# A change to a kernel

A Trainium2 kernel in raw Bass for eight cores. Each change is traced through the code before it is run; then its result is given, and at the end why.

## The inputs

From the reference program:

~~~python
D_MODEL = 2048
BATCH = 4
SEQ = 2048
DEPTH = 1
HEAD_DIM = 64
N_Q_HEADS = 16
N_KV_HEADS = 2
GQA_GROUP = N_Q_HEADS // N_KV_HEADS
ATTN_WIDTH = N_Q_HEADS * HEAD_DIM
KV_WIDTH = N_KV_HEADS * HEAD_DIM
WINDOW = 128
BLOCK = 128
MIX_WIDTH = D_MODEL
CONV_WIDTH = MIX_WIDTH - ATTN_WIDTH
CONV_KERNEL = 31
IN_WIDTH = ATTN_WIDTH + 2 * KV_WIDTH + 2 * CONV_WIDTH
D_FF = 5632
LN_EPS = 1e-5
DEEPNORM_ALPHA = (2.0 * DEPTH) ** 0.25
DEEPNORM_BETA = (8.0 * DEPTH) ** -0.25
ATTN_SCALE = 1.0 / math.sqrt(HEAD_DIM)
def setup_inputs(seed: int = 0) -> dict:
    key = jax.random.key(seed)
    ks = jax.random.split(key, 24)
    L = DEPTH
    nrm = lambda k, shape, s: jax.random.normal(k, shape, jnp.float32) * s
    gain = lambda k, n: 1.0 + nrm(k, (L, n), 0.02)
    return {
        "x": nrm(ks[0], (BATCH, SEQ, D_MODEL), 1.0),
        "ffn1_w_gate": nrm(ks[1], (L, D_MODEL, D_FF), D_MODEL ** -0.5),
        "ffn1_w_up": nrm(ks[2], (L, D_MODEL, D_FF), D_MODEL ** -0.5),
        "ffn1_w_down": nrm(ks[3], (L, D_FF, D_MODEL), D_FF ** -0.5 * DEEPNORM_BETA),
        "ln1_g": gain(ks[4], D_MODEL),
        "ln1_b": nrm(ks[5], (L, D_MODEL), 0.02),
        "w_in": nrm(ks[6], (L, D_MODEL, IN_WIDTH), D_MODEL ** -0.5),
        "b_in": nrm(ks[7], (L, IN_WIDTH), 0.02),
        "attn_sinks": nrm(ks[8], (L, N_Q_HEADS), 0.5),
        "conv_dw_w": nrm(ks[9], (L, CONV_KERNEL, CONV_WIDTH), CONV_KERNEL ** -0.5),
        "conv_dw_b": nrm(ks[10], (L, CONV_WIDTH), 0.02),
        "conv_ln_g": gain(ks[11], CONV_WIDTH),
        "conv_ln_b": nrm(ks[12], (L, CONV_WIDTH), 0.02),
        "w_out": nrm(ks[13], (L, MIX_WIDTH, D_MODEL), MIX_WIDTH ** -0.5 * DEEPNORM_BETA),
        "b_out": nrm(ks[14], (L, D_MODEL), 0.02),
        "ln2_g": gain(ks[15], D_MODEL),
        "ln2_b": nrm(ks[16], (L, D_MODEL), 0.02),
        "ffn2_w_gate": nrm(ks[17], (L, D_MODEL, D_FF), D_MODEL ** -0.5),
        "ffn2_w_up": nrm(ks[18], (L, D_MODEL, D_FF), D_MODEL ** -0.5),
        "ffn2_w_down": nrm(ks[19], (L, D_FF, D_MODEL), D_FF ** -0.5 * DEEPNORM_BETA),
        "ln3_g": gain(ks[20], D_MODEL),
        "ln3_b": nrm(ks[21], (L, D_MODEL), 0.02),
    }
~~~

## The kernel

This version passes the check below. Parts that the changes do not touch are left out, as marked.

~~~python
from contextlib import ExitStack
import numpy as np
import concourse.bass as bass
import concourse.mybir as mybir
from concourse.bass_utils import run_bass_kernel_spmd
F32 = mybir.dt.float32
BF16 = mybir.dt.bfloat16
AF = mybir.ActivationFunctionType
ALU = mybir.AluOpType
AX = mybir.AxisListType
D = 2048
DFF = 5632
NFC = DFF // 128
KC = D // 128
T = 1152
TOWN = 1024
ALPHA = 2.0 ** 0.25
EPS = 1e-5
EPSA = EPS / ALPHA ** 2
NEG = -30000.0
FB = 11
NFB = NFC // FB
NW = 8
G3 = [(0, 384), (384, 384), (768, 384)]
G2 = [(128, 512), (640, 512)]
GQ = [(128, 256), (384, 384), (768, 384)]
GV = [(96, 352), (448, 352), (800, 352)]
TILES = {1: list(range(9)), 2: list(range(1, 9))}
C_LN1G, C_LN1B, C_LN2G, C_LN2B = 0, 16, 32, 48
C_BIN = 64
C_CW = 90
C_CB = 346
C_CLG = 354
C_CLB = 362
C_SINK = 370
C_FLAG = 386
NCOL = 387
D_NSINK, D_HBG, D_EPS, D_EPSA = 0, 16, 24, 25
NCOL2 = 26
V_G1, V_B1, V_BO, V_G2, V_B2, V_G3, V_B3 = range(7)
NB = 32
NTG = 8
HS = 4 * (NTG - 1) + 1024
SA, SB, PO, PT = 4, 5, 6, 7
class Mem:
    def __init__(self, nc, stack):
        self.nc = nc
        self.stack = stack
        self.sems = {}
    def sb(self, name, shape, dt):
        return self.stack.enter_context(self.nc.sbuf_tensor(name, shape, dt))
    def sem(self, name):
        if name not in self.sems:
            self.sems[name] = self.stack.enter_context(self.nc.semaphore(name))
        return self.sems[name]
def rs(i):
    return (i + 8) % 9
def places(order):
    return {key: i for i, key in enumerate(order)}
def ffn_groups(f):
    return G3 if f == 1 else G2
def pair_order(f):
    if f == 1:
        first = [(0, 0), (1, 0), (0, 1), (1, 1), (2, 0), (2, 1), (0, 2), (1, 2), (2, 2)]
        nfirst = 3
    else:
        first = [(0, 0), (1, 0), (0, 1), (1, 1)]
        nfirst = 2
    ng = len(ffn_groups(f))
    out = [(0, c, g) for c, g in first]
    out += [(0, c, g) for c in range(nfirst, FB) for g in range(ng)]
    return out + [(fb, c, g) for fb in range(1, NFB) for c in range(FB) for g in range(ng)]
def down_order(f, fb):
    if fb < NFB - 1:
        return [(dq, i) for dq in range(4) for i in TILES[f]]
    if f == 1:
        return [(dq, i) for dq in range(2) for i in TILES[f]] + [(dq, i) for i in TILES[f] for dq in (2, 3)]
    return [(dq, i) for i in TILES[f] for dq in range(4)]
def kvq_order():
    return [(u, g) for g in range(3) for u in range(6)] + [(u, g) for u in range(6, 10) for g in range(3)]
PAIRS = {f: pair_order(f) for f in (1, 2)}
PAIR_AT = {f: places(PAIRS[f]) for f in (1, 2)}
DOWN = {(f, fb): down_order(f, fb) for f in (1, 2) for fb in range(NFB)}
DOWN_AT = {key: places(DOWN[key]) for key in DOWN}
OUT = [(dq, i) for dq in range(4) for i in TILES[2]]
OUT_BANK = [4, 5, 6, 7, 2, 3, 0, 1] + [j % 4 for j in range(8, 32)]
OUT_FREE = [0] * 8 + [max(q for q in range(j) if OUT_BANK[q] == OUT_BANK[j]) + 1 for j in range(8, 32)]
KVQ = kvq_order()
KVQ_AT = places(KVQ)
def mix_order():
    out = []
    for cc in range(8):
        for gi in range(3):
            out.append(("in", cc, gi))
            if gi == 1 and cc > 0:
                out.append(("conv", cc - 1, 0))
    return out + [("conv", 7, 0)]
MIX = mix_order()
MIX_AT = places(MIX)
PARKED = [5, 6, 7, 8]
AFF1 = PARKED + [1, 2, 3, 4]
LAG = 2
def n_down(f, fb):
    return fb * 4 * len(TILES[f])
def last_bank(pos):
    return 4 + pos if pos < 2 else (pos - 2) % 4
def down_slot(f, it):
    if f == 1 and it == 15:
        return 2, 1
    if f == 2 and it >= 14:
        return it - 12, 1
    return it % 2, it // 2 + 1
N_GU = 2 * NFC
W_KVQ = N_GU
W_CONV = W_KVQ + 10
W_OUT = W_CONV + 16
W_F2 = W_OUT + 16
N_W = W_F2 + N_GU
def w_done(w):
    if w < N_GU or w >= W_F2:
        f, v = (1, w) if w < N_GU else (2, w - W_F2)
        fb, c = divmod(v // 2, FB)
        at = PAIR_AT[f][(fb, c, len(ffn_groups(f)) - 1)]
        return ("pe_gate%d" if v % 2 == 0 else "pe_up%d") % f, at + 1
    if w < W_CONV:
        return "pe_kvq", KVQ_AT[(w - W_KVQ, 2)] + 1
    if w < W_OUT:
        v = w - W_CONV
        return ("pe_ca" if v % 2 == 0 else "pe_cg"), (v // 2 + 1) * 3
    return "pe_out", 8 * ((w - W_OUT) // 4 + 1)
def w_wait(e, m, w):
    e.wait_ge(m.sem("w%d" % (w % NW)), 16 * (w // NW + 1))
def pe_unit(e, m, w, out, src, signal):
    for k in range(KC):
        mm = e.matmul(out, m.wring[:, w % NW, k, :], src(k), start=(k == 0), stop=(k == KC - 1))
    mm.then_inc(signal, 1)
def pe_tiles_normal(e, m, ln, n):
    e.wait_ge(m.sem("act_xb" + ln), 8 * n)
    e.wait_ge(m.sem("dve_xb" + ln), 8 * n)
def pe_turn(e, m, ln, n):
    if ln == "1" and n == 0:
        e.wait_ge(m.sem("idb"), 16)
    e.wait_ge(m.sem("act_tn" + ln), n + 1)
    for b in range(2):
        if n > 0:
            e.wait_ge(m.sem(("act_xb" if b == 0 else "dve_xb") + ln), 8 * n)
        for k in range(8):
            mm = e.transpose(m.psb[b][:, k * 128:(k + 1) * 128],
                             m.tn[:, n % 2, (8 * b + k) * 128:(8 * b + k + 1) * 128], m.idb[:, 0:128])
        mm.then_inc(m.sem("pe_tr" + ln), 1)
def pe_pair(e, m, f, i):
    fb, c, g = PAIRS[f][i]
    t0, n = ffn_groups(f)[g]
    wg = (0 if f == 1 else W_F2) + 2 * (fb * FB + c)
    if i >= 2:
        e.wait_ge(m.sem("dve_h%d" % f), i - 1)
    if g == 0:
        w_wait(e, m, wg)
    if f == 1 and fb == 0 and c == 0:
        for k in range(KC):
            if k % 4 == 0:
                e.wait_ge(m.sem("x%d_%d" % (g, k // 4)), 16)
            mm = e.matmul(m.ps[2 * (i % 2)][:, 0:n], m.wring[:, wg % NW, k, :], m.xb[:, k, t0:t0 + n],
                          start=(k == 0), stop=(k == KC - 1))
        mm.then_inc(m.sem("pe_gate1"), 1)
    else:
        if f == 2 and fb == 0 and c == 0:
            pe_tiles_normal(e, m, "2", 4 * (g + 1))
        pe_unit(e, m, wg, m.ps[2 * (i % 2)][:, 0:n], lambda k: m.xb[:, k, t0:t0 + n], m.sem("pe_gate%d" % f))
    if g == 0:
        w_wait(e, m, wg + 1)
    pe_unit(e, m, wg + 1, m.ps[2 * (i % 2) + 1][:, 0:n], lambda k: m.xb[:, k, t0:t0 + n], m.sem("pe_up%d" % f))
def pe_down(e, m, f, fb, dq, i, bank):
    slot = down_slot(f, fb * 4 + dq)[0]
    for c in range(FB):
        mm = e.matmul(m.ps[bank][:, :], m.hT[:, c, i * 128:(i + 1) * 128], m.dslot[slot][:, c, :],
                      start=(c == 0), stop=(c == FB - 1))
    mm.then_inc(m.sem("pe_dn%d" % f), 1)
def pe_ffn(e, m, f):
    i = 2 if f == 2 else 0
    for fb in range(NFB):
        while i < len(PAIRS[f]) and PAIRS[f][i][0] == fb:
            pe_pair(e, m, f, i)
            i += 1
        base = n_down(f, fb)
        for pos, (dq, tile) in enumerate(DOWN[(f, fb)]):
            d = base + pos
            if dq == 0:
                g = tile // 3 if f == 1 else (tile - 1) // 4
                e.wait_ge(m.sem("dve_h%d" % f), PAIR_AT[f][(fb, FB - 1, g)] + 1)
            if tile == TILES[f][0]:
                slot, times = down_slot(f, fb * 4 + dq)
                e.wait_ge(m.sem("d%d_%d" % (f, slot)), 16 * times)
            if fb < NFB - 1:
                if d >= 2:
                    e.wait_ge(m.sem("dve_r%d" % f), d - 1)
                pe_down(e, m, f, fb, dq, tile, 4 + d % 2)
            else:
                if pos == 2:
                    e.wait_ge(m.sem("dve_h%d" % f), i)
                if pos < 2:
                    e.wait_ge(m.sem("dve_r%d" % f), base)
                elif pos >= 6:
                    e.wait_ge(m.sem("dve_r%d" % f), d - 3)
                pe_down(e, m, f, fb, dq, tile, last_bank(pos))
                if f == 1 and dq == 3 and tile >= LAG:
                    pe_turn(e, m, "1", tile - LAG)
def pe_attn(e, m, it):
    t = it + 3
    if 0 <= t < NB:
        b, i = t // 8, 1 + t % 8
        if t >= 1:
            e.wait_ge(m.sem("dve_s"), 2 * t)
        for a in range(2):
            for half in range(2):
                mm = e.matmul(m.ps[SA if half == 0 else SB][:, a * 256:(a + 1) * 256],
                              m.qT[half * 64:(half + 1) * 64, 2 * b + a, (i - 1) * 128:i * 128],
                              m.kT[half * 64:(half + 1) * 64, (i - 1) * 128:(i + 1) * 128],
                              start=True, stop=True)
                if a == 1:
                    mm.then_inc(m.sem("pe_s"), 1)
    t = it + 1
    if 0 <= t < NB:
        e.wait_ge(m.sem("act_e"), t + 1)
        if t >= 1:
            e.wait_ge(m.sem("act_pT"), t)
        for p in range(4):
            for blk in range(2):
                mm = e.transpose(m.psb[1][:, (p * 2 + blk) * 128:(p * 2 + blk + 1) * 128],
                                 m.e_buf[:, t % 2, p, blk * 128:(blk + 1) * 128], m.idb[:, 0:128])
        mm.then_inc(m.sem("pe_pT"), 1)
    t = it
    if 0 <= t < NB:
        i = 1 + t % 8
        e.wait_ge(m.sem("act_pT"), t + 1)
        if t >= 1:
            e.wait_ge(m.sem("dve_ao"), t)
        if t >= 2:
            e.wait_ge(m.sem("act_ao"), t // 2)
        for p in range(4):
            for blk in range(2):
                mm = e.matmul(m.ps[PO][:, p * 64:(p + 1) * 64], m.pT[:, t % 2, p * 2 + blk, :],
                              m.vv[:, i - 1 + blk, (p // 2) * 64:(p // 2 + 1) * 64],
                              start=(blk == 0), stop=(blk == 1))
        mm.then_inc(m.sem("pe_po"), 1)
def pe_attn_tail(e, m, it):
    t = it - 1
    if 0 <= t < NB and t % 2 == 1:
        e.wait_ge(m.sem("dve_ao"), t + 1)
        for c in range(2):
            for blk in range(2):
                mm = e.transpose(m.psb[0][:, 512 + (c * 2 + blk) * 128:512 + (c * 2 + blk + 1) * 128],
                                 m.ao[:, (t // 2) % 2, blk, c * 128:(c + 1) * 128], m.idb[:, 0:128])
        mm.then_inc(m.sem("pe_ao"), 1)
def pe_mix_free(e, m, n):
    if n < 2:
        return
    kind, cc, gi = MIX[n - 2]
    if kind == "in":
        e.wait_ge(m.sem("dve_glu"), 3 * cc + gi + 1)
    else:
        e.wait_ge(m.sem("act_cv"), 4 * (cc + 1))
def pe_in(e, m, cc, gi, it):
    n = MIX_AT[("in", cc, gi)]
    t0, size = GV[gi]
    wa = W_CONV + 2 * cc
    pe_mix_free(e, m, n)
    if gi == 0:
        w_wait(e, m, wa)
    pe_unit(e, m, wa, m.ps[2 * (n % 2)][:, 0:size], lambda k: m.xb[:, k, t0:t0 + size], m.sem("pe_ca"))
    pe_attn_tail(e, m, it)
    if gi == 0:
        w_wait(e, m, wa + 1)
    pe_unit(e, m, wa + 1, m.ps[2 * (n % 2) + 1][:, 0:size], lambda k: m.xb[:, k, t0:t0 + size], m.sem("pe_cg"))
def pe_conv(e, m, cc, it):
    n = MIX_AT[("conv", cc, 0)]
    pe_mix_free(e, m, n)
    if cc < 7:
        e.wait_ge(m.sem("hs"), 64 * (cc + 1))
    e.wait_ge(m.sem("dve_dg"), cc + 1)
    hs = m.hs if cc < 7 else m.hs7
    for gi in range(2):
        if cc == 7:
            e.wait_ge(m.sem("hs7_%d" % gi), 64)
        for j in range(NTG):
            for q in range(4):
                mm = e.matmul(m.ps[2 * (n % 2) + gi][32 * q:32 * (q + 1), 0:512], m.dg[:, cc % 2, q * NTG + j, :],
                              hs[:, q, 4 * j + gi * 512:4 * j + gi * 512 + 512],
                              start=(j == 0), stop=(j == NTG - 1))
        mm.then_inc(m.sem("pe_cv"), 1)
        if gi == 0:
            pe_attn_tail(e, m, it)
def pe_program(e, m):
    pe_ffn(e, m, 1)
    pe_turn(e, m, "1", 7)
    it = -3
    for j, (u, g) in enumerate(KVQ):
        w = W_KVQ + u
        t0, n = (G3 if u < 2 else GQ)[g]
        if g == 0:
            w_wait(e, m, w)
        if u == 0:
            pe_tiles_normal(e, m, "1", 3 * (g + 1))
        if j >= 4:
            e.wait_ge(m.sem("act_kvq"), j - 3)
        else:
            e.wait_ge(m.sem("dve_r1"), n_down(1, NFB) - 3 + j)
        pe_unit(e, m, w, m.ps[(j + 2) % 4][:, 0:n], lambda k: m.xb[:, k, t0:t0 + n], m.sem("pe_kvq"))
        if j == 1:
            pe_turn(e, m, "1", 8)
        if j == 17:
            e.wait_ge(m.sem("act_kvq"), KVQ_AT[(1, 2)] + 1)
            pe_tiles_normal(e, m, "1", 9)
            for i in range(8):
                mm = e.transpose(m.psb[1][:, i * 128:(i + 1) * 128], m.vT[:, i * 128:(i + 1) * 128], m.idb[:, 0:128])
            mm.then_inc(m.sem("pe_v"), 1)
            e.transpose(m.psb[0][:, 0:128], m.vT[:, 1024:1152], m.idb[:, 0:128]).then_inc(m.sem("pe_v"), 1)
        if j >= 18 and j % 2 == 1:
            if j == 19:
                e.wait_ge(m.sem("act_kvq"), 18)
            if j == 21:
                e.wait_ge(m.sem("dve_v"), 2)
            pe_attn_tail(e, m, it)
            pe_attn(e, m, it)
            it += 1
    e.wait_ge(m.sem("act_kvq"), len(KVQ))
    for n in range(len(MIX) - 1):
        kind, cc, gi = MIX[n]
        if kind == "in":
            pe_in(e, m, cc, gi, it)
        else:
            pe_conv(e, m, cc, it)
        pe_attn(e, m, it)
        it += 1
    def half(j, lo, hi):
        dq, i = OUT[j]
        t0 = (i - 1) * 128
        for k in range(lo, hi):
            src = m.qT[:, k, t0:t0 + 128] if k < 8 else m.hall[:, k - 8, t0:t0 + 128]
            w = m.wout_at(dq, k)
            mm = e.matmul(m.ps[OUT_BANK[j]][:, :], src, w, start=(k == 0), stop=(k == KC - 1))
        return mm
    e.wait_ge(m.sem("act_ao"), NB // 2)
    w_wait(e, m, W_OUT)
# ... lines 345 to 359 left out
    e.wait_ge(m.sem("dve_s2c"), 14)
    e.matmul(m.ps[1][:], m.avgC[:], m.S2c[:, 512:1024], start=True, stop=True).then_inc(m.sem("pe_stc"), 1)
    w_wait(e, m, W_OUT + 2)
    w_wait(e, m, W_OUT + 3)
    e.wait_ge(m.sem("dve_nmrc"), 2)
    half(6, 0, 8)
    half(7, 0, 8)
    for g in range(2):
        for k in range(8, KC):
            e.wait_ge(m.sem("act_co"), g * 8 + k - 7)
            for j in range(4 * g, 4 * g + 4):
                mm = half(j, k, k + 1)
                if k == KC - 1:
                    mm.then_inc(m.sem("pe_out"), 1)
    for j in range(8, len(OUT)):
        dq, i = OUT[j]
        if i == 1:
            for kq in range(4):
                w_wait(e, m, W_OUT + 4 * dq + kq)
        e.wait_ge(m.sem("dve_o"), OUT_FREE[j])
        half(j, 0, KC).then_inc(m.sem("pe_out"), 1)
        if dq == 3 and i - 1 >= LAG:
            pe_turn(e, m, "2", i - 1 - LAG)
    pe_turn(e, m, "2", 6)
    e.wait_ge(m.sem("dve_o"), 30)
    pe_pair(e, m, 2, 0)
    pe_turn(e, m, "2", 7)
    e.wait_ge(m.sem("dve_o"), 32)
    pe_pair(e, m, 2, 1)
    pe_ffn(e, m, 2)
def act_std(e, m, ln, i, value, sign=1.0):
    e.wait_ge(m.sem("dve_st" + ln), value)
    e.activation(m.st[:, i, 2:3], m.st[:, i, 1:2], AF.Sqrt, bias=m.cst2[:, D_EPSA:D_EPSA + 1],
                 scale=sign).then_inc(m.sem("act_std" + ln), 1)
def act_tn(e, m, ln, n):
    i = n if ln == "1" else n + 1
    e.wait_ge(m.sem("dve_st" + ln), 3 * (n + 1))
    if n >= 2:
        e.wait_ge(m.sem("pe_tr" + ln), 2 * (n - 1))
    e.activation(m.tn[:, n % 2, :], m.r[:, rs(i), :], AF.Identity, bias=m.st[:, i, 3:4],
                 scale=m.st[:, i, 2:3]).then_inc(m.sem("act_tn" + ln), 1)
def act_xb(e, m, ln, n):
    i = n if ln == "1" else n + 1
    gc, bc = (C_LN1G, C_LN1B) if ln == "1" else (C_LN2G, C_LN2B)
    e.wait_ge(m.sem("pe_tr" + ln), 2 * n + 1)
    for k in range(8):
        e.activation(m.xb[:, k, i * 128:(i + 1) * 128], m.psb[0][:, k * 128:(k + 1) * 128], AF.Identity,
                     bias=m.cst[:, bc + k:bc + k + 1],
                     scale=m.cst[:, gc + k:gc + k + 1]).then_inc(m.sem("act_xb" + ln), 1)
def act_silu(e, m, f, i):
    fb, c, g = PAIRS[f][i]
    n = ffn_groups(f)[g][1]
    e.wait_ge(m.sem("pe_gate%d" % f), i + 1)
    if i >= 2:
        e.wait_ge(m.sem("dve_h%d" % f), i - 1)
    e.activation(m.sil[:, i % 2, 0:n], m.ps[2 * (i % 2)][:, 0:n], AF.Silu).then_inc(m.sem("act_sil%d" % f), 1)
def act_kvq(e, m, j):
    u, g = KVQ[j]
    t0, n = (G3 if u < 2 else GQ)[g]
    out = m.kT[:, t0:t0 + n] if u == 0 else m.vT[:, t0:t0 + n] if u == 1 else m.qT[:, u - 2, t0 - 128:t0 - 128 + n]
    col = C_BIN + (8 if u == 0 else 9 if u == 1 else u - 2)
    e.wait_ge(m.sem("pe_kvq"), j + 1)
    e.activation(out, m.ps[(j + 2) % 4][:, 0:n], AF.Identity, bias=m.cst[:, col:col + 1],
                 scale=1.0).then_inc(m.sem("act_kvq"), 1)
def act_attn(e, m, it):
    t = it + 2
    if 0 <= t < NB:
        sv = m.stt[:, t % 4, :]
        e.wait_ge(m.sem("dve_sm"), 4 * (t + 1))
        if t >= 2:
            e.wait_ge(m.sem("pe_pT"), t - 1)
        for p in range(4):
            e.activation(m.e_buf[:, t % 2, p, :], m.s_buf[:, t % 2, p, :], AF.Exp, bias=sv[:, 4 + p:5 + p],
                         scale=1.0, accum_out=sv[:, 8 + p:9 + p])
        e.activation(sv[:, 16:20], sv[:, 12:16], AF.Exp).then_inc(m.sem("act_e"), 1)
    t = it + 1
    if 0 <= t < NB:
        e.wait_ge(m.sem("pe_pT"), t + 1)
        if t >= 2:
            e.wait_ge(m.sem("pe_po"), t - 1)
        e.activation(m.pT[:, t % 2].rearrange("p a b -> p (a b)"), m.psb[1][:, :], AF.Copy).then_inc(m.sem("act_pT"), 1)
def act_attn_tail(e, m, it):
    t = it - 1
    if 0 <= t < NB and t % 2 == 1:
        b, i = t // 8, t % 8
        e.wait_ge(m.sem("pe_ao"), t // 2 + 1)
        e.activation(m.qT[:, 2 * b:2 * b + 2, (i - 1) * 128:(i + 1) * 128],
                     m.psb[0][:, 512:1024].rearrange("p (c t) -> p c t", c=2), AF.Copy).then_inc(m.sem("act_ao"), 1)
def act_conv(e, m, cc):
    b = m.cst[:, C_CB + cc:C_CB + cc + 1]
    n = MIX_AT[("conv", cc, 0)]
    for gi in range(2):
        e.wait_ge(m.sem("pe_cv"), 2 * cc + gi + 1)
        src = m.ps[2 * (n % 2) + gi][:, 0:512]
        e.activation(m.acc(cc, gi), src, AF.Identity, bias=b, scale=1.0).then_inc(m.sem("act_cv"), 1)
        q = 2 * (cc - 1) + gi
        if q >= 2:
            e.wait_ge(m.sem("dve_s2c"), q - 1)
        out = m.S2c[:, gi * 512:(gi + 1) * 512] if cc == 0 else m.sqc[q % 2]
        e.activation(out, src, AF.Square, bias=b, scale=1.0).then_inc(m.sem("act_cv"), 1)
def act_conv_rstd(e, m, g):
    e.wait_ge(m.sem("pe_stc"), g + 1)
    e.activation(m.m2c[:, g, :], m.ps[0][:, :], AF.Square).then_inc(m.sem("act_m2c"), 1)
    e.wait_ge(m.sem("dve_varc"), g + 1)
    e.activation(m.m2c[:, g, :], m.m2c[:, g, :], AF.Ln, bias=m.cst2[:, D_EPS:D_EPS + 1], scale=1.0).then_inc(m.sem("act_lnc"), 1)
    e.wait_ge(m.sem("act_lnc"), g + 1)
    e.activation(m.S1c[:, g * 512:(g + 1) * 512], m.m2c[:, g, :], AF.Exp, scale=-0.5).then_inc(m.sem("act_rstdc"), 1)
def act_program(e, m):
    for i in range(len(PAIRS[1])):
        act_silu(e, m, 1, i)
    e.wait_ge(m.sem("cst"), 32)
    e.wait_ge(m.sem("idb"), 16)
    e.wait_ge(m.sem("dve_cst"), 4)
    for n in range(9):
# ... lines 474 to 478 left out
    it = -3
# ... lines 480 to 487 left out
    for n in range(len(MIX) - 1):
        kind, cc, gi = MIX[n]
        act_attn_tail(e, m, it)
        if kind == "in":
# ... lines 492 to 495 left out
            e.activation(m.th[:, q % 2, :], m.ps[2 * (n % 2) + 1][:, 0:352], AF.Tanh,
                         bias=m.cst2[:, D_HBG + cc:D_HBG + cc + 1], scale=0.5).then_inc(m.sem("act_th"), 1)
        act_attn(e, m, it)
        it += 1
        if kind == "conv":
            if cc == 0:
                e.wait_ge(m.sem("park"), 16 * len(PARKED))
            act_conv(e, m, cc)
    act_conv(e, m, 7)
    act_conv_rstd(e, m, 0)
    act_conv_rstd(e, m, 1)
    for g in range(2):
        for k in range(8):
            e.wait_ge(m.sem("dve_addc"), g * 8 + k + 1)
            e.activation(m.hall[:, k, g * 512:(g + 1) * 512], m.acc(k, g), AF.Silu,
                         bias=m.cst[:, C_CLB + k:C_CLB + k + 1],
                         scale=m.cst[:, C_CLG + k:C_CLG + k + 1]).then_inc(m.sem("act_co"), 1)
    for n in range(8):
        act_std(e, m, "2", n + 1, 3 * n + 1)
        if n >= LAG:
            act_xb(e, m, "2", n - LAG)
        act_tn(e, m, "2", n)
    act_xb(e, m, "2", 6)
    for i in range(len(PAIRS[2])):
        act_silu(e, m, 2, i)
        if i == 0:
            act_xb(e, m, "2", 7)
    base = n_down(2, NFB - 1)
    for pos, (dq, i) in enumerate(DOWN[(2, NFB - 1)]):
        if dq == 1 and i > 1:
            act_std(e, m, "3", i - 1, 3 * (i - 1) - 1, -1.0)
        if i == 8:
# ... lines 528 to 531 left out
        x = m.r[:, rs(i), dq * 512:(dq + 1) * 512]
        e.activation(m.sil[:, 0, :], x, AF.Identity, scale=1.0 / D,
                     accum_out=m.bst[:, i, dq, 0:1]).then_inc(m.sem("act_s3"), 1)
        e.activation(m.sil[:, 1, :], x, AF.Square, scale=D ** -0.5,
                     accum_out=m.bst[:, i, dq, 1:2]).then_inc(m.sem("act_s3"), 1)
    act_std(e, m, "3", 8, 22)
def dve_bn(e, m, ln, i, dq, done, value):
    e.wait_ge(m.sem(done), value)
    e.bn_stats(m.bst[:, i, dq, :], m.r[:, rs(i), dq * 512:(dq + 1) * 512]).then_inc(m.sem("dve_bn" + ln), 1)
def dve_stats(e, m, ln, i, n, nbn):
    st = m.sem("dve_st" + ln)
    s = m.st[:, i, :]
    e.wait_ge(m.sem("dve_bn" + ln), nbn)
    e.bn_aggr(s[:, 0:2], m.bst[:, i].rearrange("p a b -> p (a b)")).then_inc(st, 1)
    e.wait_ge(m.sem("act_std" + ln), n + 1)
    e.reciprocal(s[:, 2:3], s[:, 2:3]).then_inc(st, 1)
    e.wait_ge(st, 3 * n + 2)
    e.scalar_tensor_tensor(s[:, 3:4], s[:, 0:1], -1.0, s[:, 2:3], ALU.mult, ALU.mult).then_inc(st, 1)
def dve_xb(e, m, ln, n):
    i = n if ln == "1" else n + 1
    gc, bc = (C_LN1G, C_LN1B) if ln == "1" else (C_LN2G, C_LN2B)
    e.wait_ge(m.sem("pe_tr" + ln), 2 * n + 2)
    for k in range(8, KC):
        e.tensor_scalar(m.xb[:, k, i * 128:(i + 1) * 128], m.psb[1][:, (k - 8) * 128:(k - 7) * 128],
                        m.cst[:, gc + k:gc + k + 1], m.cst[:, bc + k:bc + k + 1], ALU.mult,
                        ALU.add).then_inc(m.sem("dve_xb" + ln), 1)
def dve_affine(e, m, ln, i):
    own = m.sem("dve_aff" + ln)
    n = i if ln == "1" else i - 1
    p = AFF1.index(i) if ln == "1" else i - 1
    x = m.r[:, rs(i), :]
    e.wait_ge(m.sem("act_tn" + ln), n + 1)
    e.scalar_tensor_tensor(x, x, m.st[:, i, 0:1], m.gb[:, 0, :], ALU.subtract, ALU.mult).then_inc(own, 1)
    e.wait_ge(own, 2 * p + 1)
    e.scalar_tensor_tensor(x, x, m.st[:, i, 2:3], m.gb[:, 1, :], ALU.mult, ALU.add).then_inc(own, 1)
def dve_down(e, m, f, fb, pos):
    rsem = m.sem("dve_r%d" % f)
    dq, i = DOWN[(f, fb)][pos]
    d = n_down(f, fb) + pos
    x = m.r[:, rs(i), dq * 512:(dq + 1) * 512]
    bank = 4 + d % 2 if fb < NFB - 1 else last_bank(pos)
    if fb > 0:
        e.wait_ge(rsem, n_down(f, fb - 1) + DOWN_AT[(f, fb - 1)][(dq, i)] + 1)
    elif f == 1:
        e.wait_ge(m.sem("r%d" % i), 16)
    else:
        e.wait_ge(m.sem("dve_aff2"), 2 * i)
    e.wait_ge(m.sem("pe_dn%d" % f), d + 1)
    e.scalar_tensor_tensor(x, m.ps[bank][:, :], 0.5 / ALPHA, x, ALU.mult, ALU.add).then_inc(rsem, 1)
def dve_pair(e, m, f, i):
    fb, c, g = PAIRS[f][i]
    t0, n = ffn_groups(f)[g]
    e.wait_ge(m.sem("act_sil%d" % f), i + 1)
    e.wait_ge(m.sem("pe_up%d" % f), i + 1)
    e.tensor_tensor(m.hT[:, c, t0:t0 + n], m.sil[:, i % 2, 0:n], m.ps[2 * (i % 2) + 1][:, 0:n],
                    ALU.mult).then_inc(m.sem("dve_h%d" % f), 1)
def dve_ffn(e, m, f):
    i = 0
    for fb in range(NFB):
        while i < len(PAIRS[f]) and PAIRS[f][i][0] == fb:
            dve_pair(e, m, f, i)
            if f == 2 and i == 0:
                dve_xb(e, m, "2", 7)
            if f == 2 and 2 <= i < 10:
                if i == 2:
                    e.wait_ge(m.sem("gb"), 80)
                dve_affine(e, m, "2", i - 1)
            i += 1
        if f == 1 and fb == 0:
            e.wait_ge(m.sem("cst"), 32)
            e.tensor_scalar(m.cst2[:, D_NSINK:D_NSINK + 16], m.cst[:, C_SINK:C_SINK + 16], -1.0, None,
                            ALU.mult).then_inc(m.sem("dve_cst"), 1)
            e.tensor_scalar(m.cst2[:, D_HBG:D_HBG + 8], m.cst[:, C_BIN + 18:C_BIN + 26], 0.5, None,
                            ALU.mult).then_inc(m.sem("dve_cst"), 1)
            e.memset(m.cst2[:, D_EPS:D_EPS + 1], EPS).then_inc(m.sem("dve_cst"), 1)
            e.memset(m.cst2[:, D_EPSA:D_EPSA + 1], EPSA).then_inc(m.sem("dve_cst"), 1)
        if fb < NFB - 1:
            for pos in range(len(DOWN[(f, fb)])):
                dve_down(e, m, f, fb, pos)
def dve_last1(e, m):
    base = n_down(1, NFB - 1)
    for pos, (dq, i) in enumerate(DOWN[(1, NFB - 1)]):
        dve_down(e, m, 1, NFB - 1, pos)
        dve_bn(e, m, "1", i, dq, "dve_r1", base + pos + 1)
        if dq == 3:
            dve_stats(e, m, "1", i, i, pos + 1)
            if i >= LAG:
                dve_xb(e, m, "1", i - LAG)
    dve_xb(e, m, "1", 7)
    dve_xb(e, m, "1", 8)
def dve_last2(e, m):
# ... lines 623 to 625 left out
    for n in range(8):
        i = n + 1
        x, t = m.r[:, rs(n), :], m.st[:, n, :]
        for dq in range(4):
# ... lines 630 to 632 left out
            if n > 0 and dq == 0:
                e.wait_ge(m.sem("act_s3"), 8 * n)
                e.tensor_reduce(t[:, 0:2], m.bst[:, n, :, 0:2].rearrange("p d s -> p s d"), AX.X, ALU.add).then_inc(st, 1)
                e.wait_ge(st, 3 * n - 2)
                e.scalar_tensor_tensor(t[:, 1:2], t[:, 0:1], t[:, 0:1], t[:, 1:2], ALU.mult, ALU.subtract).then_inc(st, 1)
            if n > 0 and dq == 1:
                e.wait_ge(m.sem("act_std3"), n)
                e.reciprocal(t[:, 2:3], t[:, 2:3]).then_inc(st, 1)
                e.scalar_tensor_tensor(x, x, t[:, 0:1], m.g3[:, :], ALU.subtract, ALU.mult).then_inc(ysem, 1)
            if n > 0 and dq == 2:
                e.wait_ge(st, 3 * n)
                e.wait_ge(ysem, 2 * n - 1)
                e.scalar_tensor_tensor(x, x, t[:, 2:3], m.b3[:, :], ALU.mult, ALU.add).then_inc(ysem, 1)
    s = m.st[:, 8, :]
    e.wait_ge(m.sem("dve_bn3"), 4)
# ... lines 648 to 651 left out
    for q in range(4):
        x = m.r[:, rs(8), q * 512:(q + 1) * 512]
        e.scalar_tensor_tensor(x, x, s[:, 0:1], m.g3[:, q * 512:(q + 1) * 512], ALU.subtract, ALU.mult).then_inc(ysem, 1)
        e.wait_ge(ysem, 14 + 2 * q + 1)
        e.scalar_tensor_tensor(x, x, s[:, 2:3], m.b3[:, q * 512:(q + 1) * 512], ALU.mult, ALU.add).then_inc(ysem, 1)
def dve_attn(e, m, it):
    t = it + 2
    if 0 <= t < NB:
# ... lines 660 to 667 left out
        e.scalar_tensor_tensor(sv[:, 4:8], sv[:, 0:4], -1.0, m.cst2[:, D_NSINK + 4 * b:D_NSINK + 4 * b + 4],
                               ALU.mult, ALU.min).then_inc(sm, 1)
        e.wait_ge(sm, 4 * t + 2)
        e.tensor_tensor(sv[:, 12:16], m.cst[:, C_SINK + 4 * b:C_SINK + 4 * b + 4], sv[:, 4:8], ALU.add).then_inc(sm, 1)
        e.memset(sv[:, 8:12], 0.0).then_inc(sm, 1)
    t = it + 3
    if 0 <= t < NB:
# ... lines 675 to 677 left out
        for x, bank in enumerate((SA, SB)):
            e.wait_ge(m.sem("pe_s"), 2 * t + x + 1)
            e.scalar_tensor_tensor(m.s_buf[:, t % 2, 2 * x:2 * x + 2, :], m.ps[bank][:, :].rearrange("p (h k) -> p h k", h=2),
                                   0.125, m.msk[:, mcol:mcol + 256].unsqueeze(1).to_broadcast([128, 2, 256]),
                                   ALU.mult, ALU.add).then_inc(m.sem("dve_s"), 1)
    t = it
    if 0 <= t < NB:
# ... lines 685 to 694 left out
        e.tensor_tensor(
            m.ao[:, (t // 2) % 2, t % 2, :].rearrange("p (a two d) -> p two a d", two=2, d=64),
            m.ps[PO][:, 0:256].rearrange("p (two a d) -> p two a d", two=2, a=2),
            sv[:, 16:20].rearrange("p (two a) -> p two a", two=2).unsqueeze(3).to_broadcast([128, 2, 2, 64]),
            ALU.mult).then_inc(m.sem("dve_ao"), 1)
def dve_diag(e, m, cc):
    if cc >= 2:
        e.wait_ge(m.sem("pe_cv"), 2 * (cc - 1))
    e.tensor_tensor(m.dg[:, cc % 2], m.idb[:, 128:160].unsqueeze(1).to_broadcast([128, 32, 32]),
                    m.cst[:, C_CW + cc * 32:C_CW + (cc + 1) * 32].unsqueeze(2).to_broadcast([128, 32, 32]),
                    ALU.mult).then_inc(m.sem("dve_dg"), 1)
def dve_sumc(e, m, cc):
    s1, s2 = m.sem("dve_s1c"), m.sem("dve_s2c")
# ... lines 708 to 721 left out
def dve_rstd(e, m, g):
    e.wait_ge(m.sem("act_m2c"), g + 1)
    e.tensor_tensor(m.m2c[:, g, :], m.ps[1][:, :], m.m2c[:, g, :], ALU.subtract).then_inc(m.sem("dve_varc"), 1)
    e.wait_ge(m.sem("act_rstdc"), g + 1)
    e.scalar_tensor_tensor(m.S2c[:, g * 512:(g + 1) * 512], m.ps[0][:, :], -1.0, m.S1c[:, g * 512:(g + 1) * 512],
                           ALU.mult, ALU.mult).then_inc(m.sem("dve_nmrc"), 1)
def dve_program(e, m):
    dve_ffn(e, m, 1)
    dve_last1(e, m)
    e.wait_ge(m.sem("gb"), 48)
    e.scalar_tensor_tensor(m.gb[:, 1, :], m.bo[:, :], 1.0 / ALPHA, m.gb[:, 1, :], ALU.mult, ALU.add).then_inc(m.sem("dve_bo"), 1)
    e.wait_ge(m.sem("dve_bo"), 1)
    for i in AFF1:
        dve_affine(e, m, "1", i)
    e.wait_ge(m.sem("dve_aff1"), 16)
    e.memset(m.avgC[:], 1.0 / 1024).then_inc(m.sem("dve_avg"), 1)
    e.wait_ge(m.sem("idb"), 16)
    e.memset(m.hall[:, :, 1056:1058], 0.0).then_inc(m.sem("dve_avg"), 1)
    dve_diag(e, m, 0)
    dve_diag(e, m, 1)
    e.wait_ge(m.sem("pe_v"), 1)
    e.tensor_copy(m.vv[:, 0:8, :], m.psb[1][:, :].rearrange("p (a b) -> p a b", a=8)).then_inc(m.sem("dve_v"), 1)
    e.wait_ge(m.sem("pe_v"), 2)
    e.tensor_copy(m.vv[:, 8, :], m.psb[0][:, 0:128]).then_inc(m.sem("dve_v"), 1)
    it = -3
    for j in range(18, len(KVQ), 2):
        dve_attn(e, m, it)
        it += 1
    for n in range(len(MIX) - 1):
# ... lines 751 to 758 left out
        e.wait_ge(m.sem("act_th"), q + 1)
        e.tensor_scalar(th, th, 1.0, 0.5, ALU.add, ALU.mult).then_inc(m.sem("dve_th"), 1)
        e.wait_ge(m.sem("dve_th"), q + 1)
        e.wait_ge(m.sem("pe_ca"), q + 1)
        e.scalar_tensor_tensor(m.hall[:, cc, gi * 352:(gi + 1) * 352], m.ps[2 * (n % 2)][:, 0:352],
                               m.cst[:, C_BIN + 10 + cc:C_BIN + 11 + cc], th, ALU.add, ALU.mult).then_inc(m.sem("dve_glu"), 1)
        if gi == 0:
            e.wait_ge(m.sem("dve_glu"), q + 1)
            e.tensor_scalar(m.hall[:, cc, 0:32], m.hall[:, cc, 0:32], m.cst[:, C_FLAG:C_FLAG + 1], None,
                            ALU.mult).then_inc(m.sem("dve_halo"), 1)
        if gi == 2 and cc > 0:
            dve_sumc(e, m, cc - 1)
# ... lines 771 to 774 left out
    for g in range(2):
        rstd, nmr = m.S1c[:, g * 512:(g + 1) * 512], m.S2c[:, g * 512:(g + 1) * 512]
        for k in range(8):
            if g == 0 and k == 3:
                dve_rstd(e, m, 1)
            x = m.acc(k, g)
            e.tensor_tensor(x, x, rstd, ALU.mult).then_inc(m.sem("dve_uc"), 1)
            e.wait_ge(m.sem("dve_uc"), g * 8 + k + 1)
            e.wait_ge(m.sem("dve_nmrc"), g + 1)
            e.tensor_tensor(x, x, nmr, ALU.add).then_inc(m.sem("dve_addc"), 1)
    for j, (dq, i) in enumerate(OUT):
# ... lines 786 to 790 left out
        e.wait_ge(m.sem("pe_out"), j + 1)
        e.scalar_tensor_tensor(x, m.ps[OUT_BANK[j]][:, :], 1.0 / ALPHA, x, ALU.mult, ALU.add).then_inc(m.sem("dve_o"), 1)
        dve_bn(e, m, "2", i, dq, "dve_o", j + 1)
        if dq == 3:
# ... lines 795 to 800 left out
def pool_unit(e, m, w):
    if w >= N_W:
        return
    if w >= NW:
        name, value = w_done(w - NW)
        e.wait_ge(m.sem(name), value)
    e.dma_start(out=m.wring[:, w % NW].rearrange("p k f -> p (k f)"), in_=m.wst[w]).then_inc(m.sem("w%d" % (w % NW)), 16)
def pool_x(e, m, g):
    t0, n = G3[g]
    for kq in range(4):
        e.dma_start(out=m.xb[:, kq * 4:(kq + 1) * 4, t0:t0 + n],
                    in_=m.xin[g, :, kq * 4 * n:(kq + 1) * 4 * n].rearrange("p (k t) -> p k t", k=4)
                    ).then_inc(m.sem("x%d_%d" % (g, kq)), 16)
# ... lines 814 to 818 left out
        fb, dq = divmod(it - 2, 4)
# ... lines 820 to 828 left out
def pool_ffn(e, m, f):
    w0 = 0 if f == 1 else W_F2
    for fb in range(NFB):
        for c in range(FB):
            w = w0 + 2 * (fb * FB + c) + NW
            pool_unit(e, m, w)
            pool_unit(e, m, w + 1)
            if fb == 0 and c == 3:
                pool_down(e, m, f, 0)
                pool_down(e, m, f, 1)
# ... lines 839 to 844 left out
def pool_program(e, m):
# ... lines 846 to 853 left out
    for w in (6, 7):
        pool_unit(e, m, w)
    e.dma_start(out=m.idb[:], in_=m.idn_d[:, :]).then_inc(m.sem("idb"), 16)
    pool_ffn(e, m, 1)
    for w in range(W_KVQ + NW, W_F2 + NW):
        pool_unit(e, m, w)
    pool_ffn(e, m, 2)
def sp_row(e, m, out, v):
    e.dma_start(out=out, in_=m.vec_d[v:v + 1, :].to_broadcast([128, D])).then_inc(m.sem("gb"), 16)
def sp_shift_in(e, m, cc, g, lo, hi):
    e.wait_ge(m.sem("hall_out"), 16 * (cc + 1 + (1 if g == 1 else 0)))
    to, sem = (m.hs, "hs") if cc < 7 else (m.hs7, "hs7_%d" % g)
    src = m.hall_d[cc].rearrange("(q p) t -> p q t", q=4)
    for s in range(4):
        e.dma_start(out=to[32 * s:32 * (s + 1), :, lo:hi], in_=src[:, :, 2 + s + lo:2 + s + hi]).then_inc(m.sem(sem), 16)
def sp_shift(e, m, cc):
    if cc < 7:
        e.wait_ge(m.sem("dve_glu"), 3 * (cc + 1))
        e.wait_ge(m.sem("dve_halo"), cc + 1)
        e.dma_start(out=m.hall_d[cc], in_=m.hall[:, cc, :]).then_inc(m.sem("hall_out"), 16)
        if cc == 0:
            e.wait_ge(m.sem("park"), 16 * len(PARKED))
        else:
            e.wait_ge(m.sem("pe_cv"), 2 * cc)
        sp_shift_in(e, m, cc, 0, 0, HS)
        return
    e.wait_ge(m.sem("dve_glu"), 23)
    e.wait_ge(m.sem("dve_halo"), 8)
    e.dma_start(out=m.hall_d[7, :, 0:704], in_=m.hall[:, 7, 0:704]).then_inc(m.sem("hall_out"), 16)
    e.wait_ge(m.sem("pe_cg"), 24)
    sp_shift_in(e, m, 7, 0, 0, 540)
    e.wait_ge(m.sem("dve_glu"), 24)
    e.dma_start(out=m.hall_d[7, :, 704:1058], in_=m.hall[:, 7, 704:1058]).then_inc(m.sem("hall_out"), 16)
    sp_shift_in(e, m, 7, 1, 540, HS)
def sp_program(e, m):
    e.wait_ge(m.sem("pe_gate1"), 9)
    for i in TILES[1]:
        e.dma_start(out=m.r[:, rs(i), :], in_=m.xrow[i * 128:(i + 1) * 128, :]).then_inc(m.sem("r%d" % i), 16)
    e.dma_start(out=m.cst[:], in_=m.cst_d[:, :]).then_inc(m.sem("cst"), 16)
    e.dma_start(out=m.msk[:], in_=m.msk_d[:, :]).then_inc(m.sem("cst"), 16)
    e.wait_ge(m.sem("pe_dn1"), n_down(1, NFB))
    sp_row(e, m, m.gb[:, 0, :], V_G1)
    sp_row(e, m, m.gb[:, 1, :], V_B1)
    sp_row(e, m, m.bo[:, :], V_BO)
    for n, i in enumerate(PARKED):
        e.wait_ge(m.sem("dve_aff1"), 2 * (n + 1))
        e.dma_start(out=m.parked[n], in_=m.r[:, rs(i), :]).then_inc(m.sem("park"), 16)
    e.wait_ge(m.sem("act_tn1"), 9)
    e.wait_ge(m.sem("dve_avg"), 2)
    for cc in range(8):
        sp_shift(e, m, cc)
    for n, i in enumerate(PARKED):
        if n == 0:
            e.wait_ge(m.sem("pe_cv"), 14)
        else:
            e.wait_ge(m.sem("act_co"), 8 + 2 * n)
        e.dma_start(out=m.r[:, rs(i), :], in_=m.parked[n]).then_inc(m.sem("r%d" % i), 16)
    e.wait_ge(m.sem("act_co"), 16)
    sp_row(e, m, m.gb[:, 0, :], V_G2)
    sp_row(e, m, m.gb[:, 1, :], V_B2)
    e.wait_ge(m.sem("pe_up2"), len(PAIRS[2]))
    sp_row(e, m, m.g3[:, :], V_G3)
    sp_row(e, m, m.b3[:, :], V_B3)
    for n in range(7):
        e.wait_ge(m.sem("dve_y"), 2 * (n + 1))
        e.dma_start(out=m.y[n * 128:(n + 1) * 128, :], in_=m.r[:, rs(n + 1), :]).then_inc(m.sem("y"), 16)
    for q in range(4):
        e.wait_ge(m.sem("dve_y"), 14 + 2 * (q + 1))
        e.dma_start(out=m.y[896:1024, q * 512:(q + 1) * 512],
                    in_=m.r[:, rs(8), q * 512:(q + 1) * 512]).then_inc(m.sem("y"), 16)
    e.wait_ge(m.sem("y"), 16 * 11)
def build_program():
    nc = bass.Bass("TRN2", target_bir_lowering=False, dynamic_dma_scratch_size=4096)
    dt_in = lambda name, shape: nc.dram_tensor(name, shape, F32, kind="ExternalInput").ap()
    with ExitStack() as stack:
        m = Mem(nc, stack)
        m.xin = dt_in("xin", [3, 128, KC * 384])
        m.xrow = dt_in("xrow", [T, D])
        m.cst_d = dt_in("cst", [128, NCOL])
        m.vec_d = dt_in("vec", [7, D])
        m.msk_d = dt_in("msk", [128, 512])
        m.idn_d = dt_in("idn", [128, 160])
        m.wst = dt_in("wst", [N_W, 128, KC * 128])
        m.wdn = dt_in("wdn", [2 * NFB * 4, 128, FB * 512])
        m.hall_d = nc.dram_tensor("hall_d", [8, 128, 1058], BF16, kind="Internal").ap()
        m.parked = nc.dram_tensor("parked", [4, 128, D], F32, kind="Internal").ap()
        m.y = nc.dram_tensor("y", [TOWN, D], F32, kind="ExternalOutput").ap()
        sb = m.sb
        m.xb = sb("xb", [128, KC, T], BF16)
        m.r = sb("r", [128, 9, D], F32)
        m.wring = sb("wring", [128, NW, KC, 128], BF16)
        m.cst = sb("cst_sb", [128, NCOL], F32)
        m.cst2 = sb("cst2", [128, NCOL2], F32)
        m.msk = sb("msk_sb", [128, 512], F32)
        m.idb = sb("idb", [128, 160], BF16)
        m.bst = sb("bst", [128, 9, 4, 6], F32)
        m.st = sb("st", [128, 9, 4], F32)
        area = sb("area", [128, 19136], F32)
        def carve(at, shape, dt):
            n = int(np.prod(shape))
            words = n if dt == F32 else n // 2
            ap = area[:, at // 4:at // 4 + words]
            if dt != F32:
                ap = ap.bitcast(dt)
            if len(shape) == 2:
                return ap.rearrange("p (a b) -> p a b", a=shape[0])
            if len(shape) == 3:
                return ap.rearrange("p (a b c) -> p a b c", a=shape[0], b=shape[1])
            return ap
        m.hT = carve(0, [FB, T], BF16)
        m.sil = carve(47872, [2, 512], F32)
        m.tn = carve(51968, [2, D], BF16)
        m.gb = carve(60160, [2, D], F32)
        ring = m.wring[:, 2:5].rearrange("p a b c -> p (a b c)")[:, 0:FB * 512].rearrange("p (c d) -> p c d", c=FB)
# ... lines 968 to 992 left out
        def acc(cc, gi):
            at = 2 * HS + cc * 1024 + gi * 512
            return mix[:, at:at + 512] if cc < 7 else free[:, gi * 512:(gi + 1) * 512]
        m.acc = acc
        def wout_at(dq, k):
            unit = m.wring[:, (W_OUT + 4 * dq + k // 4) % NW].rearrange("p a b -> p (a b)")
            return unit[:, (k % 4) * 512:(k % 4 + 1) * 512]
        m.wout_at = wout_at
        m.ps = [stack.enter_context(nc.psum_tensor("ps%d" % i, [128, 512], F32)) for i in range(8)]
        m.psb = [m.ps[6][:, :].bitcast(BF16), m.ps[7][:, :].bitcast(BF16)]
# ... lines 1003 to 1024 left out
def _masks(half):
    qi = np.arange(128)[:, None]
    kj = np.arange(256)[None, :]
    valid = (kj >= qi + 1) & (kj <= qi + 128)
    mb = np.where(valid, 0.0, NEG).astype(np.float32)
    ma = mb.copy()
    if half == 0:
        ma[:, :128] = NEG
    return np.concatenate([ma, mb], axis=1)
def _head_rows():
    return np.concatenate([np.arange(h * 64, h * 64 + 64) for j in range(8) for h in (j, 8 + j)])
def _in_columns():
    return np.concatenate([_head_rows(), np.arange(1024, 1024 + 256 + 2048)])
def _col_units(W):
    K, N = W.shape
    return W.reshape(K // 128, 128, N // 128, 128).transpose(2, 1, 0, 3).reshape(N // 128, 128, K)
def _pairs(a, b):
    return np.stack([a, b], axis=1).reshape(2 * a.shape[0], a.shape[1], a.shape[2])
def _out_units(W):
    return W.reshape(4, 4, 128, 4, 512).transpose(3, 0, 2, 1, 4).reshape(16, 128, 2048)
def _weight_stream(inp):
    f32 = lambda k: np.asarray(inp[k][0], np.float32)
    win = _col_units(f32("w_in")[:, _in_columns()])
    wout = f32("w_out")[np.concatenate([_head_rows(), np.arange(1024, 2048)])]
    return np.ascontiguousarray(np.concatenate([
        _pairs(_col_units(f32("ffn1_w_gate")), _col_units(f32("ffn1_w_up"))),
        win[8:10], win[0:8], _pairs(win[10:18], win[18:26]), _out_units(wout),
        _pairs(_col_units(f32("ffn2_w_gate")), _col_units(f32("ffn2_w_up")))]))
def _down_parts(W):
    return W.reshape(NFB, FB, 128, 4, 512).transpose(0, 3, 2, 1, 4).reshape(NFB * 4, 128, FB * 512)
def make_in_maps(inp):
    x = np.ascontiguousarray(inp["x"], np.float32)
    shared = {
# ... lines 1058 to 1062 left out
        "idn": np.concatenate([np.eye(128, dtype=np.float32), np.tile(np.eye(32, dtype=np.float32), (4, 1))], axis=1),
# ... lines 1064 to 1078 left out
def kernel(**inputs):
    inp = {k: np.asarray(v) for k, v in inputs.items()}
    nc = build_program()
    in_maps = make_in_maps(inp)
    res = run_bass_kernel_spmd(nc, in_maps, core_ids=list(range(8)))
    out = np.empty((4, 2048, D), np.float32)
    for c in range(8):
        b, half = c // 2, c % 2
        out[b, half * 1024:(half + 1) * 1024] = res.results[c]["y"]
    return out
~~~

## The check

Each version is built for the chip and then run in the instruction-level simulator with its race detector on. The run must end, and the outputs must be finite and agree with the reference within bounds. A version can fail by a data race, a semaphore race, a deadlock, NaN or inf, wrong values, a read of memory that it has not written, or a refusal by the build. The simulator fills memory that was never written with NaN and refuses most reads of bytes that still belong to an earlier tile.

## Change 1, to the kernel above

~~~diff
--- before.py
+++ after.py
@@ -100,6 +100,7 @@
 PARKED = [5, 6, 7, 8]
 AFF1 = PARKED + [1, 2, 3, 4]
 LAG = 2
+NXA = 6
 def n_down(f, fb):
     return fb * 4 * len(TILES[f])
 def last_bank(pos):
@@ -135,19 +136,8 @@
         mm = e.matmul(out, m.wring[:, w % NW, k, :], src(k), start=(k == 0), stop=(k == KC - 1))
     mm.then_inc(signal, 1)
 def pe_tiles_normal(e, m, ln, n):
-    e.wait_ge(m.sem("act_xb" + ln), 8 * n)
-    e.wait_ge(m.sem("dve_xb" + ln), 8 * n)
-def pe_turn(e, m, ln, n):
-    if ln == "1" and n == 0:
-        e.wait_ge(m.sem("idb"), 16)
-    e.wait_ge(m.sem("act_tn" + ln), n + 1)
-    for b in range(2):
-        if n > 0:
-            e.wait_ge(m.sem(("act_xb" if b == 0 else "dve_xb") + ln), 8 * n)
-        for k in range(8):
-            mm = e.transpose(m.psb[b][:, k * 128:(k + 1) * 128],
-                             m.tn[:, n % 2, (8 * b + k) * 128:(8 * b + k + 1) * 128], m.idb[:, 0:128])
-        mm.then_inc(m.sem("pe_tr" + ln), 1)
+    e.wait_ge(m.sem("act_xb" + ln), NXA * n)
+    e.wait_ge(m.sem("dve_xb" + ln), (KC - NXA) * n)
 def pe_pair(e, m, f, i):
     fb, c, g = PAIRS[f][i]
     t0, n = ffn_groups(f)[g]
@@ -203,8 +193,6 @@
                 elif pos >= 6:
                     e.wait_ge(m.sem("dve_r%d" % f), d - 3)
                 pe_down(e, m, f, fb, dq, tile, last_bank(pos))
-                if f == 1 and dq == 3 and tile >= LAG:
-                    pe_turn(e, m, "1", tile - LAG)
 def pe_attn(e, m, it):
     t = it + 3
     if 0 <= t < NB:
@@ -292,7 +280,6 @@
             pe_attn_tail(e, m, it)
 def pe_program(e, m):
     pe_ffn(e, m, 1)
-    pe_turn(e, m, "1", 7)
     it = -3
     for j, (u, g) in enumerate(KVQ):
         w = W_KVQ + u
@@ -306,9 +293,8 @@
         else:
             e.wait_ge(m.sem("dve_r1"), n_down(1, NFB) - 3 + j)
         pe_unit(e, m, w, m.ps[(j + 2) % 4][:, 0:n], lambda k: m.xb[:, k, t0:t0 + n], m.sem("pe_kvq"))
-        if j == 1:
-            pe_turn(e, m, "1", 8)
         if j == 17:
+            e.wait_ge(m.sem("idb"), 16)
             e.wait_ge(m.sem("act_kvq"), KVQ_AT[(1, 2)] + 1)
             pe_tiles_normal(e, m, "1", 9)
             for i in range(8):
@@ -378,12 +364,8 @@
                 w_wait(e, m, W_OUT + 4 * dq + kq)
         e.wait_ge(m.sem("dve_o"), OUT_FREE[j])
         half(j, 0, KC).then_inc(m.sem("pe_out"), 1)
-        if dq == 3 and i - 1 >= LAG:
-            pe_turn(e, m, "2", i - 1 - LAG)
-    pe_turn(e, m, "2", 6)
     e.wait_ge(m.sem("dve_o"), 30)
     pe_pair(e, m, 2, 0)
-    pe_turn(e, m, "2", 7)
     e.wait_ge(m.sem("dve_o"), 32)
     pe_pair(e, m, 2, 1)
     pe_ffn(e, m, 2)
@@ -395,16 +377,16 @@
     i = n if ln == "1" else n + 1
     e.wait_ge(m.sem("dve_st" + ln), 3 * (n + 1))
     if n >= 2:
-        e.wait_ge(m.sem("pe_tr" + ln), 2 * (n - 1))
+        e.wait_ge(m.sem("turn%s_%d" % (ln, n % 2)), 16 * (n // 2))
     e.activation(m.tn[:, n % 2, :], m.r[:, rs(i), :], AF.Identity, bias=m.st[:, i, 3:4],
                  scale=m.st[:, i, 2:3]).then_inc(m.sem("act_tn" + ln), 1)
 def act_xb(e, m, ln, n):
     i = n if ln == "1" else n + 1
     gc, bc = (C_LN1G, C_LN1B) if ln == "1" else (C_LN2G, C_LN2B)
-    e.wait_ge(m.sem("pe_tr" + ln), 2 * n + 1)
-    for k in range(8):
-        e.activation(m.xb[:, k, i * 128:(i + 1) * 128], m.psb[0][:, k * 128:(k + 1) * 128], AF.Identity,
-                     bias=m.cst[:, bc + k:bc + k + 1],
+    e.wait_ge(m.sem("turn%s_%d" % (ln, n % 2)), 16 * (n // 2 + 1))
+    for k in range(NXA):
+        x = m.xb[:, k, i * 128:(i + 1) * 128]
+        e.activation(x, x, AF.Identity, bias=m.cst[:, bc + k:bc + k + 1],
                      scale=m.cst[:, gc + k:gc + k + 1]).then_inc(m.sem("act_xb" + ln), 1)
 def act_silu(e, m, f, i):
     fb, c, g = PAIRS[f][i]
@@ -550,10 +532,10 @@
 def dve_xb(e, m, ln, n):
     i = n if ln == "1" else n + 1
     gc, bc = (C_LN1G, C_LN1B) if ln == "1" else (C_LN2G, C_LN2B)
-    e.wait_ge(m.sem("pe_tr" + ln), 2 * n + 2)
-    for k in range(8, KC):
-        e.tensor_scalar(m.xb[:, k, i * 128:(i + 1) * 128], m.psb[1][:, (k - 8) * 128:(k - 7) * 128],
-                        m.cst[:, gc + k:gc + k + 1], m.cst[:, bc + k:bc + k + 1], ALU.mult,
+    e.wait_ge(m.sem("turn%s_%d" % (ln, n % 2)), 16 * (n // 2 + 1))
+    for k in range(NXA, KC):
+        x = m.xb[:, k, i * 128:(i + 1) * 128]
+        e.tensor_scalar(x, x, m.cst[:, gc + k:gc + k + 1], m.cst[:, bc + k:bc + k + 1], ALU.mult,
                         ALU.add).then_inc(m.sem("dve_xb" + ln), 1)
 def dve_affine(e, m, ln, i):
     own = m.sem("dve_aff" + ln)
@@ -885,12 +867,19 @@
     e.wait_ge(m.sem("dve_glu"), 24)
     e.dma_start(out=m.hall_d[7, :, 704:1058], in_=m.hall[:, 7, 704:1058]).then_inc(m.sem("hall_out"), 16)
     sp_shift_in(e, m, 7, 1, 540, HS)
+def sp_turn(e, m, ln, n):
+    i = n if ln == "1" else n + 1
+    e.wait_ge(m.sem("act_tn" + ln), n + 1)
+    e.dma_start_transpose(out=m.xb[:, :, i * 128:(i + 1) * 128], in_=m.tn[:, n % 2, :]).then_inc(m.sem("turn%s_%d" % (ln, n % 2)), 16)
 def sp_program(e, m):
     e.wait_ge(m.sem("pe_gate1"), 9)
     for i in TILES[1]:
         e.dma_start(out=m.r[:, rs(i), :], in_=m.xrow[i * 128:(i + 1) * 128, :]).then_inc(m.sem("r%d" % i), 16)
     e.dma_start(out=m.cst[:], in_=m.cst_d[:, :]).then_inc(m.sem("cst"), 16)
     e.dma_start(out=m.msk[:], in_=m.msk_d[:, :]).then_inc(m.sem("cst"), 16)
+    e.wait_ge(m.sem("pe_up1"), len(PAIRS[1]))
+    for n in range(9):
+        sp_turn(e, m, "1", n)
     e.wait_ge(m.sem("pe_dn1"), n_down(1, NFB))
     sp_row(e, m, m.gb[:, 0, :], V_G1)
     sp_row(e, m, m.gb[:, 1, :], V_B1)
@@ -911,6 +900,8 @@
     e.wait_ge(m.sem("act_co"), 16)
     sp_row(e, m, m.gb[:, 0, :], V_G2)
     sp_row(e, m, m.gb[:, 1, :], V_B2)
+    for n in range(8):
+        sp_turn(e, m, "2", n)
     e.wait_ge(m.sem("pe_up2"), len(PAIRS[2]))
     sp_row(e, m, m.g3[:, :], V_G3)
     sp_row(e, m, m.b3[:, :], V_B3)
~~~

### Trace

1. Hunks in order.
 - `NXA = 6`: new split of the 16 k-chunks, ACT 6 and DVE 10.
 - `pe_tiles_normal`: thresholds become 6n and 10n; `pe_turn` is deleted, with its `idb`, `act_tn`, `act_xb`, `dve_xb` waits and its `pe_tr` increments.
 - `pe_ffn`, `pe_program`: the calls to `pe_turn` go; an `idb` wait appears at j == 17.
 - `act_tn`, `act_xb`, `dve_xb`: wait on `turn<ln>_<n%2>`; the affine is now in place on `xb`, with no PSUM read.
 - `sp_turn`: an SP DMA transpose from `tn[:, n%2]` to `xb[:, :, i*128:(i+1)*128]`; nine calls for LN1 before the `pe_dn1` wait, eight for LN2 after the G2/B2 rows.

2. Operand shapes. The source is [128, 2048] bf16, one `tn` slot; the destination is [128, 16, 128] bf16 with chunk step 1152. The needed result is xb[p, k, t] = tn[t, 128k + p], which the PE transposes of 128-column chunks produced. The Trainium skill allows a plain DMA transpose from SP (HWDGE), with an SBUF destination, 2-byte dtype, and partitions a multiple of 16; 128 qualifies. Destination starts are i*256 bytes plus k*2304 bytes, both multiples of 32, and `xb` holds 36864 bytes per partition. Whether the builder folds the 16 chunks in exactly this order is not printed; the natural row order 128k + p fits the shape.

3. Stream exclusivity. Could two transposing streams be in flight? Every `dma_start_transpose` is in `sp_turn`, on SP alone; Pool carries ordinary loads. The skill's corruption case needs two different streams, so it does not arise.

4. LN1 destination: is anything still reading `xb`? Readers in FFN1 are gate and up matmuls. SP runs `e.wait_ge(m.sem("pe_up1"), len(PAIRS[1]))`, and pairs number 33 for fb 0 (9 + 8*3) and 132 overall. Each up unit increments once on its last matmul, and matmuls finish in program order, so at 132 all reads of `xb` are over. The first transpose also needs `act_tn1 >= 1`. Closed.

5. `tn` slots and counts, LN1. n=0 and 1: no turn wait. n=2: `turn1_0 >= 16*(2//2)=16`, the completion of n=0. n=5: `turn1_1 >= 32`, n=1 and 3. n=8: `turn1_0 >= 64`, n=0, 2, 4, 6. Readers: `act_xb` n=0 waits 16, n=4 waits 48 (n=0, 2, 4), n=8 waits 80. `dve_xb` uses the same values.

 Can two transposes share one semaphore while both are in flight? Transpose n+2 waits `act_tn1 >= n+3`; that increment comes from `act_tn(n+2)`, which waited for transpose n's full 16. So each partial count belongs to one DMA. LN2 names are different semaphores, and n=7 waits `16*4`. No semaphore race.

6. Progress, LN1. `act_tn(n)` needs `dve_st1 >= 3(n+1)`, from `dve_stats(n)`, which needs PE down tiles. In `dve_last1`, `dve_stats(i)` is followed by `dve_xb(i-2)`, needing transpose i-2, needing `act_tn(i-2)`, whose statistics are finished. The ACT loop lines 474 to 478 are left out; the expected std, xb(n-2), tn(n) form matches the visible LN2 loop and only looks back. PE no longer waits in the down loop beyond `dve_r1`. SP's earlier instructions are loads gated by `pe_gate1 >= 9`. The gb rows now come after the ninth transpose, and DVE asks for `gb >= 48` only after `dve_xb(8)`. No cycle.

7. `xb` in place: ACT touches k 0..5, DVE k 6..15, and both wait for the whole transpose; disjoint columns. ACT and DVE may read and write SBUF, scales and biases are [128,1] fp32 columns of `cst`, and `cst` is waited for by both engines earlier (`cst` 32). PE's waits: g=0, three tiles, act 18 and dve 30; g=2, act 54 and dve 90 = 9*10. Increments are per k, 6 and 10 per tile. In `KVQ`, u == 0 heads each g, so later units of the same g are covered, and GQ's (128,256) stays in tiles 0..2. GV comes after j == 17's nine-tile wait.

8. Waits lost with `pe_turn`. The `idb` wait was at LN1 n=0; the first PE use of `idb` is now the v transposes at j == 17, preceded by the new wait. Bank guards: `psb` is banks 6 and 7; FFN1 downs use 4, 5 and 0..3, so 6 and 7 are idle until j == 17. KVQ j=0 uses bank 2 and waits `dve_r1 >= 141`; base 108 plus pos 32 done is 141, and pos 32 is bank 2. Unaffected.

9. LN2. Transposes overwrite `xb`; its mix readers on PE precede the `pe_out` increments, and `act_tn2` follows `dve_st2`, which follows `pe_out`. Thus transpose n=0 comes after all of them. SP reaches it after `act_co >= 16`, which ACT gives before any `act_std` "2". ACT loop: n=2 does `act_xb(0)`, then `act_tn(2)` with `turn2_0 >= 16`. The last: `act_xb(7)` after `act_silu(0)`, and pair 0 needs only four tiles (24 and 40), all available from `act_xb` 0..3. Pair 2 has g=1, needs 48 and 80; tile 7 arrives from `act_xb(7)` and `dve_xb(7)`, both behind pair 0 only. No cycle.

 Banks: pair 0 takes 0 and 1 with `dve_o >= 30` (j=28 and 29); pair 1 takes 2 and 3 with 32. The removed turns did not guard these.

10. Who may overwrite `tn` while a DMA reads it? `tn` sits at bytes 51968..60160, beside `sil` and `gb`, without overlap. LN1: DVE's affines and its memsets of `avgC` and `hall` come after `dve_xb(8)`, hence after transposes 7 and 8. SP's `hs` loads come after `dve_avg >= 2`, later still. Could `act_kvq` write an overlay of `tn`? The earlier code put turn 8 after j == 1, so `qT` at j=2 onwards could have been ordered by PE alone. Where `qT` is carved (lines 968 to 992) and where `act_xb(8)` stands in ACT (480 to 487) are left out, so this remains a residual. LN2: g3 and b3 rows wait `pe_up2`, after all tiles. The extra down slots are placed in left-out lines.

11. Stale `pe_tr` waits: none remains in printed lines. The left-out regions of DVE, ACT and Pool are unseen; nothing printed suggests one.

12. Weighing. Every printed semaphore count matches, buffer reuse is chained, and no printed cycle exists. The riskiest new access is the transpose into `xb` during FFN1's last down phase; `pe_up1` at 132 closes it. Residual doubt lies with the 3-D transpose form and a hidden overlay of `tn`. The forecast is that the version passes.

Verdict before the run: it passes the check (chance of passing: 75 in 100).

### Result

The version passed the check. It also gave the right result on a Trainium2 chip.

## Why change 1 passed

A near version failed with a semaphore race:

~~~text
SemaphoreRace: Activation (I-15306) waits for semaphore $113 turn1 >= 16, which can be met by SP (I-57) (incremented it to 16) and also by SP (I-59) (incremented it to 32): on hardware the wait may pass after either.
~~~

From that version to this one:

~~~diff
--- before.py
+++ after.py
@@ -378,5 +378,5 @@
     e.wait_ge(m.sem("dve_st" + ln), 3 * (n + 1))
     if n >= 2:
-        e.wait_ge(m.sem("turn" + ln), 16 * (n - 1))
+        e.wait_ge(m.sem("turn%s_%d" % (ln, n % 2)), 16 * (n // 2))
     e.activation(m.tn[:, n % 2, :], m.r[:, rs(i), :], AF.Identity, bias=m.st[:, i, 3:4],
                  scale=m.st[:, i, 2:3]).then_inc(m.sem("act_tn" + ln), 1)
@@ -384,5 +384,5 @@
     i = n if ln == "1" else n + 1
     gc, bc = (C_LN1G, C_LN1B) if ln == "1" else (C_LN2G, C_LN2B)
-    e.wait_ge(m.sem("turn" + ln), 16 * (n + 1))
+    e.wait_ge(m.sem("turn%s_%d" % (ln, n % 2)), 16 * (n // 2 + 1))
     for k in range(NXA):
         x = m.xb[:, k, i * 128:(i + 1) * 128]
@@ -533,5 +533,5 @@
     i = n if ln == "1" else n + 1
     gc, bc = (C_LN1G, C_LN1B) if ln == "1" else (C_LN2G, C_LN2B)
-    e.wait_ge(m.sem("turn" + ln), 16 * (n + 1))
+    e.wait_ge(m.sem("turn%s_%d" % (ln, n % 2)), 16 * (n // 2 + 1))
     for k in range(NXA, KC):
         x = m.xb[:, k, i * 128:(i + 1) * 128]
@@ -871,5 +871,5 @@
     i = n if ln == "1" else n + 1
     e.wait_ge(m.sem("act_tn" + ln), n + 1)
-    e.dma_start_transpose(out=m.xb[:, :, i * 128:(i + 1) * 128], in_=m.tn[:, n % 2, :]).then_inc(m.sem("turn" + ln), 16)
+    e.dma_start_transpose(out=m.xb[:, :, i * 128:(i + 1) * 128], in_=m.tn[:, n % 2, :]).then_inc(m.sem("turn%s_%d" % (ln, n % 2)), 16)
 def sp_program(e, m):
     e.wait_ge(m.sem("pe_gate1"), 9)
~~~

The change was most exposed in the count on the transposes. Transposes 0 and 1 can both be in flight, because `act_tn` waits on a transpose only for n >= 2. The Trainium skill's DMA page says a DMA's semaphore counts engines that finish independently, so two DMAs in flight on one semaphore can fill each other's count; it asks for one semaphore per in-flight slot.

The near version counted all transposes of a LayerNorm on `"turn" + ln`. Its message names an Activation wait `turn1 >= 16` that SP I-57 (to 16) and I-59 (to 32) can both meet; these are likely transposes 0 and 1. The waits with value 16 there are `act_xb` at n = 0 and `act_tn` at n = 2; the message does not say which.

The passing version uses `"turn%s_%d" % (ln, n % 2)`. Transpose n+2 waits for `act_tn` at n+2, which waits `16 * (n // 2)` at its own n, the full count of transpose n. So at most one DMA is in flight per semaphore.

The overwrite of `xb` is held by `e.wait_ge(m.sem("pe_up1"), len(PAIRS[1]))`, 132 pairs. The version passed in the simulator and on the chip; no chip run of the near version is shown.

The trace in hindsight. Step 5 decided it: it found that "each partial count belongs to one DMA", the property the near version lacked. Its values recount: 16, 32 and 64 in `act_tn`, 16, 48 and 80 in the readers.

Step 6 is false in "PE no longer waits in the down loop beyond `dve_r1`": `dve_h1` and the `d1_` slot waits remain there. Its conclusion stands, since neither depends on a transpose.

Step 3's "Every `dma_start_transpose` is in `sp_turn`" is shown for printed lines only; Pool and ACT lines are left out. Step 6 guessed the LN1 ACT loop, and step 10 left the overlay of `tn` open. The result settles the chunk order left open in step 2, and shows that no overlay of `tn` spoiled the result.

To carry over. When a change replaces in-order PE transposes by DMAs into alternating slots, check for each wait that every DMA on its semaphore that the wait does not count is issued after that wait or after the counted DMAs have completed, by following the wait that lets the uncounted DMA be issued.
